# A change to a kernel

A Trainium2 kernel in raw Bass. Each change is traced through the code before it is run; then its result is given, and at the end why.

## The inputs

From the reference program:

~~~python
D_MODEL = 1024
BATCH = 1
SEQ = 256
DEPTH = 2
HEAD_DIM = 64
NA_HEADS = 8
DIFF_HEADS = 4
GQA_Q_HEADS = 8
GQA_KV_HEADS = 2
BRANCH_WIDTH = 512
N_BRANCHES = 3
D_FF = 2816
GRID_W = 64
NA_WIN_ROWS = 8
NA_WIN_COLS = 16
WINDOW = 128
BLOCK = 128
T5_BUCKETS = 32
T5_MAX_DIST = 128
T5_HEADS = DIFF_HEADS + GQA_Q_HEADS
NEG_INF = -1e30
EPS = 1e-6
PROJ_SPLITS = (
    NA_HEADS * HEAD_DIM, NA_HEADS * HEAD_DIM, NA_HEADS * HEAD_DIM,
    DIFF_HEADS * 2 * HEAD_DIM, DIFF_HEADS * 2 * HEAD_DIM, DIFF_HEADS * 2 * HEAD_DIM,
    GQA_Q_HEADS * HEAD_DIM, GQA_KV_HEADS * HEAD_DIM, GQA_KV_HEADS * HEAD_DIM,
)
W_IN_COLS = sum(PROJ_SPLITS)
PROJ_OFFSETS = tuple(sum(PROJ_SPLITS[:i + 1]) for i in range(len(PROJ_SPLITS) - 1))
DEPTH_2 = 1
CTX_LEN = 256
ATTN_HEADS = 8
ATTN_KV_HEADS = 2
GQA_GROUP = ATTN_HEADS // ATTN_KV_HEADS
RET_HEADS = 4
RET_QK_DIM = 64
RET_V_DIM = 128
ATTN_WIDTH = ATTN_HEADS * HEAD_DIM
RET_WIDTH = RET_HEADS * RET_V_DIM
PROJ_DIM = sum(PROJ_SIZES)
def setup_inputs(seed=0):
    out = dict(first_inputs(seed))
    for name, value in second_inputs(seed + 1).items():
        if name != "x":
            out[name + "_2"] = value
    return out
def setup_inputs(seed=0):
    import zlib
    import numpy as np
    out = dict(_drawn_inputs(seed))
    spreads = {}
    factors = {'b_gate': 8.0,
     'na_rpb': 3.671,
     'diff_subln_g': 3.543,
     'gqa_sink': 8.0,
     'b_ada_2': 5.007,
     'norm1_g_2': 3.627,
     'attn_q_norm_2': 8.0,
     'attn_k_norm_2': 8.0,
     'ret_gn_g_2': 5.542,
     'ret_gn_b_2': 8.0,
     'norm2_g_2': 3.077,
     'moe_b_grp_2': 8.0,
     'moe_b_exp_2': 7.673}
    for name, (base, spread) in spreads.items():
        noise = np.random.default_rng([zlib.crc32(name.encode()), seed]).standard_normal(out[name].shape)
        drawn = base * np.exp(spread * noise) if base else spread * noise
        out[name] = jnp.asarray(drawn.astype(out[name].dtype))
    for name, factor in factors.items():
        out[name] = (out[name] * factor).astype(out[name].dtype)
    return out
~~~

## The kernel

This version passes the check below. Parts that the changes do not touch are left out, as marked.

~~~python
import math
from contextlib import ExitStack
import numpy as np
import concourse.bass as bass
from concourse import mybir
ALU = mybir.AluOpType
ACT = mybir.ActivationFunctionType
F32 = mybir.dt.float32
FR = mybir.dt.float32r
U32 = mybir.dt.uint32
I32 = mybir.dt.int32
AX = mybir.AxisListType
P = 128
T = 256
TT = T // P
D = 1024
KD = D // P
# ... lines 18 to 20 left out
HD = 64
# ... lines 22 to 29 left out
SLOTS = 64
QUAD = 4
BLOCKS = -(-((T * TOP_K + EXPERTS * (SLOTS - 1)) // SLOTS) // QUAD) * QUAD
# ... lines 33 to 36 left out
ZONE = 4 * (2304 + 22 * 256 + 12 * 256 + 16 * 256 + 3072 + 4608 + 2048 + 1024)
# ... lines 38 to 42 left out
WORK = 4
CONST = {}
# ... lines 45 to 51 left out
CONST_KEPT = CONST_N - 1024
# ... lines 53 to 60 left out
def constants():
    c = np.zeros((P, CONST_N + 3 * P), np.float32)
    def put(name, a):
        at, n = CONST[name]
# ... lines 65 to 73 left out
    row, col = (t // 64).astype(np.float32), (t % 64).astype(np.float32)
# ... lines 75 to 189 left out
class Turns:
    def __init__(self):
        self.n = 0
    def bank(self):
        return WORK + self.n % WORK
# ... lines 195 to 197 left out
def build(nc, I, out):
    ctx = ExitStack()
    with ctx:
        def sb(name, shape, dt=F32):
            return ctx.enter_context(nc.sbuf_tensor(name, shape, dt))
        def ev(name):
            return ctx.enter_context(nc.semaphore(name))
        ps = ctx.enter_context(nc.psum_tensor("ps", [P, 8, 512], F32))
# ... lines 206 to 210 left out
        xT = sb("xT", [P, KD, T])
        mT = sb("mT", [P, KD, T])
        rs = sb("rs", [P, T])
        rstd = sb("rstd", [P, T])
        rstd_of = sb("rstd_of", [P, TT])
        C = sb("C", [P, CONST_KEPT])
        ones = sb("ones", [P, P])
        vec = sb("vec", [P, 256])
        eps = sb("eps", [P, 1])
# ... lines 220 to 222 left out
        sm = sb("sm", [P, 4, 2])
# ... lines 224 to 227 left out
        lamt = sb("lamt", [P, 8])
# ... lines 229 to 262 left out
        V, QK, yT, gT, Z, T5, S, PT, hh = zone(
            ("V", [P, TT, 1152], F32), ("QK", [P, 22, T], F32), ("yT", [P, 12, T], F32), ("gT", [P, 16, T], F32),
            ("Z", [P, NA_H, 6 * 64], F32), ("T5", [P, 12, 3 * P], F32), ("S", [P, 4, 2 * T], F32),
            ("PT", [P, 2, 2 * T], F32), ("hh", [P, KD, T], FR))
# ... lines 267 to 272 left out
        hT = zone(("gap", [P, ZONE // 4], F32), ("hT", [P, KD, T], F32))[1]
        h2h, h2l, XT, Sel, Sel_a, SelW, SelW_a, SelT, sgE, hidE, hidT, yS, \
            place, slot, blocks, scan, first, ring_zone = zone(
            ("h2h", [P, TT, D], FR), ("h2l", [P, TT, D], FR), ("XT", [P, 2, KD, QUAD * SLOTS], F32),
            ("Sel", [P, TT, 2 * P], FR), ("Sel_a", [P, TT, 2 * P], F32), ("SelW", [P, 2, TT, P], F32),
            ("SelW_a", [P, TT, P], F32), ("SelT", [P, 2, T], F32),
            ("sgE", [P, 512], F32), ("hidE", [P, 512], F32), ("hidT", [P, HIDDEN, P], F32), ("yS", [P, D], F32),
# ... lines 280 to 284 left out
        xtok = flat(mT[:, :, :]).rearrange("p (a n) -> p a n", a=TT)
        ctok = flat(gT[:, 0:8, :]).rearrange("p (a n) -> p a n", a=TT)
        otok = flat(mT[:, :, :]).rearrange("p (a n) -> p a n", a=TT)
# ... lines 288 to 303 left out
        tmpD = flat(mT[:, :, :])[:, 0:512]
        earlier, slot_no = moe_const[:, 0:P], moe_const[:, P:3 * P]
        def by_part(a, j):
            at = (j % 2) * 64
            return a[:, j // 2, :].rearrange("p (k m) -> p k m", k=KD)[:, :, at:at + 64]
        def const(name, rows=P):
            at, n = CONST[name]
            return C[0:rows, at:at + n]
        def col(name, k=0):
            return vec[:, VEC[name][0] + k:VEC[name][0] + k + 1]
        def cols(name):
# ... lines 315 to 320 stand in the diff
        t5_rep = nc.dram_tensor("t5_rep", (12, P, 512), F32, kind="Internal").ap()
        def load_na(queue, l):
            for half in range(2):
                first = l * NA_H * NA_SHIFTS * NA_ROW + (1 - half) * P + NA_SHIFTS - 1
                for h in range(NA_H):
                    src = bass.AP(tensor=na_rep.tensor, offset=first + h * NA_SHIFTS * NA_ROW,
# ... lines 327 to 329 left out
        mod_scr = nc.dram_tensor("mod_scr", (D,), F32, kind="Internal").ap()
# ... lines 331 to 343 left out
        sum_ready = ev("sum_of_squares_ready")
        part_ready = ev("partial_sums_ready")
# ... lines 346 to 351 left out
        sq_ready = ev("squares_ready")
# ... lines 353 to 413 left out
        selw_ready = ev("weighted_selection_ready")
        route_a = ev("route_arg")
        route_e = ev("route_exp")
        route = ev("route_ready")
        last_ready = ev("last_results_ready")
        last_norm = ev("last_norm_factor_ready")
# ... lines 420 to 426 stand in the diff
        ada_loaded = [ev(f"ada_loaded{i}") for i in range(2)]
        ada_used = ev("ada_used")
        plan = stream_plan()
        split_at = [i for i, piece in enumerate(plan) if piece[0] in SPLIT]
        split_no = {i: n for n, i in enumerate(split_at)}
        plain_no = {i: n for n, i in enumerate(i for i in range(len(plan)) if i not in split_no)}
# ... lines 433 to 435 left out
        def piece_place(i):
# ... lines 437 to 443 left out
            else:
                tile = (hl_place[:, :], flat(mT[:, :, :]), flat(hT[:, :, :]))[n - RING_OVER - RING_ZONE]
# ... lines 446 to 453 left out
        def piece_source(kind, key, c, half):
            if kind == "ffn_down":
                w = I["ffn_w_down"][key[0], key[1]]
                at = (2 * c + half) * P
                return w[at:at + P, :].rearrange("(k p) n -> p k n", p=P)
            if kind == "w_branch":
                return I["w_branch"][key, c // 4].rearrange("(k p) n -> p k n", p=P)[:, :, (c % 4) * 256:(c % 4 + 1) * 256]
            if kind in ("ffn_gate", "ffn_up"):
                w = I["ffn_w_gate" if kind == "ffn_gate" else "ffn_w_up"][key[0], key[1]]
            elif kind in ("moe_gate", "moe_up"):
                w = I["moe_w_gate_2" if kind == "moe_gate" else "moe_w_up_2"][0, bass.ds(key, 1)]
                return w.rearrange("o (p k) n -> p (o k) n", k=KD)[:, 4 * c:4 * c + 4, :]
            elif kind == "moe_down":
                w = I["moe_w_down_2"][0, bass.ds(key, 1)]
                return w.rearrange("o (p k) n -> p (o k) n", k=HIDDEN)[:, 2 * c:2 * c + 2, :]
            else:
                w = {"w_in": I["w_in"], "w_gate": I["w_gate"], "w_o": I["w_o"],
                     "w_in2": I["w_in_2"], "w_out2": I["w_out_2"]}[kind][key]
            return w.rearrange("(k p) n -> p k n", p=P)[:, 4 * half:4 * half + 4, c * 256:(c + 1) * 256]
        @block.sync
        def _(sp):
            due = Due()
            sp.dma_start(C[:, 0:P], I["consts"][:, 0:P]).then_inc(first_loads, 16)
            sp.dma_start(xtok, I["x"][0].rearrange("(a p) n -> p a n", p=P)).then_inc(xload, 16)
            sp.dma_start(vrow[0:48, 0, :], I["norm_g"].rearrange("l i (k p) -> (l i k) p", p=P)).then_inc(first_loads, 16)
            def spread(dst, src, n):
                row = bass.AP(tensor=src.tensor, offset=0, ap=[[0, P], [1, n]])
                sp.dma_start(dst, row).then_inc(loads, 16)
            def later_loads():
                sp.dma_start(C[:, P:CONST_KEPT], I["consts"][:, P:CONST_KEPT]).then_inc(loads, 16)
                sp.dma_start(PT[0:12, 1, :], I["consts"][0:12, CONST_KEPT + 512:CONST_N]).then_inc(loads, 16)
                sp.dma_start(bucket, I["consts"][0:32, CONST_KEPT:CONST_KEPT + 512]).then_inc(loads, 16)
                sp.dma_start(table[:, :], I["rel_bias_table"]).then_inc(loads, 16)
                spread(sink[:, :], I["gqa_sink"], 16)
                spread(lamrow, I["diff_lambda"], 512)
                spread(dec[:, 0:4], I["ret_decay_fwd_2"], 4)
                spread(dec[:, 4:8], I["ret_decay_bwd_2"], 4)
                spread(rb[:, 0:4], I["moe_b_grp_2"], 4)
                spread(rb[:, 8:40], I["moe_b_exp_2"], 32)
                sp.dma_start(WR[:, :, 0:4], I["moe_w_grp_2"][0].rearrange("(k p) n -> p k n", p=P)).then_inc(loads, 16)
                sp.dma_start(WR[:, :, 8:40], I["moe_w_exp_2"][0].rearrange("(k p) n -> p k n", p=P)).then_inc(loads, 16)
            def load_ada(u):
# ... lines 496 to 501 left out
                w = I["w_ada_2"][0].rearrange("(k p) n -> p k n", p=P)
                for half in range(2):
                    sp.dma_start(ada_w[ada_buffer(u)][:, half, :].rearrange("p (k n) -> p k n", k=4),
                                 w[:, 4 * half:4 * half + 4, u * 256:(u + 1) * 256])\
                        .then_inc(ada_loaded[ada_buffer(u)], 16)
            def first_experts(pieces):
                for n in pieces:
                    if n == RING_RAW:
# ... lines 510 to 515 stand in the diff
                        sp.wait_ge(x_turned, 1)
                    if n < RING_RAW:
                        last = max(moe_at - RAW + (slot - moe_at) % RAW for slot in (2 * n, 2 * n + 1))
                        sp.wait_ge(plain_used, plain_no[last] + 1)
                    kind, e, c, half = plan[moe_at + n]
                    src = piece_source(kind, e, c, half)
                    tile, loaded, _ = piece_place(moe_at + n)
                    sp.dma_start(tile.rearrange("p (k n) -> p k n", k=src.shape[1]), src).then_inc(loaded, 16)
            def stream(first, last):
                expert = {}
                for i in range(first, last):
# ... lines 527 to 549 left out
                    if plan[i] == ("w_in2", 0, CHUNK[ORDER[0]], 0):
                        sp.dma_start(moe_const[:, :], I["consts"][:, CONST_MOE:]).then_inc(moe_load, 16)
# ... lines 552 to 557 left out
                    if plan[i] == ("ffn_gate", (1, 1), 3, 0):
                        sp.dma_start(ctok, I["ctx_2"][0].rearrange("(a p) n -> p a n", p=P)).then_inc(cload, 16)
# ... lines 560 to 564 left out
            def repeat_rows(scratch, rows, n):
                return bass.AP(tensor=scratch.tensor, offset=0, ap=[[n, rows.shape[0]], [0, rows.shape[1]], [1, n]])
            def load_t5():
                sp.wait_ge(repeated, 32)
                sp.wait_ge(setup, 2)
                src = bass.AP(tensor=t5_rep.tensor, offset=P - 1, ap=[[511, P], [P * 512, 12], [1, 3 * P]])
# ... lines 571 to 575 left out
            sp.dma_start(pads, I["na_rpb"][:, :, 4:11, :]).then_inc(pad_load, 16)
# ... lines 577 to 597 left out
            for j in (0, 2, 1, 3):
                tt, q = j // 2, j % 2
                if tt == 0:
                    sp.wait_ge(otile, due(otile))
                else:
                    sp.wait_ge(otile_act, due(otile_act))
                sp.dma_start(out[0, tt * P:(tt + 1) * P, q * 512:(q + 1) * 512],
                                        otok[:, tt, q * 512:(q + 1) * 512]).then_inc(stored, 16)
            sp.wait_ge(stored, due(stored, 64))
        @block.tensor
        def _(pe):
# ... lines 609 to 611 left out
            def mm(o, lhsT, rhs, start, stop, then=None, **kw):
                ins = nc.tensor.matmul(o, lhsT, rhs, start=start, stop=stop, skip_group_check=True, **kw)
                if then is not None:
                    ins.then_inc(then, 1)
                elif st["pairs"]:
                    ins.then_inc(pair_used, st["pairs"])
                    st["pairs"] = 0
                elif st["ada"]:
                    ins.then_inc(ada_used, st["ada"])
                    st["ada"] = 0
                elif st["plain"]:
                    ins.then_inc(plain_used, st["plain"])
                    st["plain"] = 0
                return ins
            def keep_busy(bank, n):
                for _ in range(n):
                    mm(bank[:, 0:P], ones[:, :], ones[:, :], True, True)
# ... lines 629 to 632 left out
            def begin():
                if turns.n >= WORK:
                    pe.wait_ge(work_free, turns.n - WORK + 1)
# ... lines 636 to 653 left out
            def at(w, a, n=P):
# ... lines 655 to 675 left out
            def squares_by_strip():
                for k in range(KD):
                    if k % 2 == 0:
                        pe.wait_ge(sq_ready, due(sq_ready))
                    at = k % 4 * 32
                    mm(ps[at:at + 32, 0, 0:T], ones[:, 0:32], mT[:, k, :], k < 4, k >= 4,
                       then=sum_ready if k == KD - 1 else None)
            def squares_of_strips():
                pe.wait_ge(part_ready, due(part_ready))
# ... lines 685 to 717 left out
            def late_vectors():
# ... lines 719 to 721 left out
                nc.tensor.transpose(bank[:, 128:128 + VEC_B], vrow[0:VEC_B, 1, :],
                                    ident[0:VEC_B, 0:VEC_B]).then_inc(work_ready, 1)
# ... lines 724 to 776 left out
            nc.tensor.transpose(bank[:, 0:48], vrow[0:48, 0, :], ident[0:48, 0:48]).then_inc(work_ready, 1)
# ... lines 778 to 790 left out
            for l in range(DEPTH):
# ... lines 792 to 852 left out
                for s in range(MIX_STEPS):
# ... lines 854 to 903 left out
                    if s == NORM_SUMS:
                        pe.wait_ge(sq_ready, due(sq_ready))
# ... lines 906 to 951 left out
            def block_sums(bank):
                for k in range(KD):
                    if k % 2 == 0:
                        pe.wait_ge(sq_ready, due(sq_ready))
# ... lines 956 to 959 left out
            def side(kind, piece):
                n = 512 if piece in (0, 1, 4, 5) else 256
                if kind == "ss":
                    pe.wait_ge(sq_ready, due(sq_ready))
# ... lines 964 to 1051 left out
            def group_squares():
                bank = begin()
                for h in range(4):
                    if h % 2 == 0:
                        pe.wait_ge(sq_ready, due(sq_ready))
# ... lines 1057 to 1067 left out
            def logits_and_squares(b):
# ... lines 1069 to 1072 left out
                for k in (2 * b, 2 * b + 1):
                    at = k % 2 * 64
                    mm(ps[at:at + 64, 0, 0:T], WG[:, k, :], xT[:, k, :], k < 2, k >= KD - 2,
                       then=lg_ready if k == KD - 1 else None)
                pe.wait_ge(sq_ready, due(sq_ready))
                for k in (2 * b, 2 * b + 1):
                    at = k % 4 * 32
# ... lines 1080 to 1106 left out
            pe.wait_ge(part_ready, due(part_ready))
            for tt in range(TT):
                mm(ps[:, 1, tt:tt + 1], rs[:, tt * P:(tt + 1) * P], ones[:, 0:1], tt == 0, tt == 1,
                   then=sum_ready if tt else None)
# ... lines 1111 to 1115 left out
            for j in range(4):
                bank = begin()
                for f in range(4):
                    k = (j % 2) * 4 + f
                    ins = nc.tensor.transpose(bank[:, f * P:(f + 1) * P], hT[:, k, (j // 2) * P:(j // 2 + 1) * P], ident)
# ... lines 1121 to 1123 left out
            keep_busy(ps[:, WORK - 1, :], BUSY["route"])
# ... lines 1125 to 1128 left out
            mm(bank[:, n:3 * n], ones[:, :], flat(chosen[:, :, :]), False, False)
            mm(bank[:, 2 * n:3 * n], ones[:, :], chosen[:, 0, :], False, True, then=work_ready)
            turns.step()
            def gather(quad):
                if quad == 0:
                    keep_busy(ps[:, WORK - 1, :], BUSY["select"])
# ... lines 1135 to 1146 left out
            def turn_selection(pair):
                pe.wait_ge(selw_ready, pair // 2 + 1)
                bank = begin()
                for tt in range(TT):
                    ins = nc.tensor.transpose(bank[:, tt * P:(tt + 1) * P], SelW[:, pair % 2, tt, :], ident)
# ... lines 1152 to 1159 left out
            def hidden_product(kind, pair, x_idx=None):
                bank = begin()
                for j in range(2):
                    w = [take(kind) for e in range(2)]
                    for i in range(4):
                        k = 4 * j + i
                        for e in range(2):
                            if x_idx is not None and k % 2 + e == 0:
                                dve_did(x_idx - 3 + k // 2)
                            at = (pair % 2 * 2 + e) * SLOTS
                            mm(bank[e * SLOTS:(e + 1) * SLOTS, :], XT[:, pair // 2 % 2, k, at:at + SLOTS],
# ... lines 1171 to 1174 left out
            def turn_hidden():
                bank = begin()
                for c in range(HIDDEN):
                    ins = nc.tensor.transpose(bank[:, c * P:(c + 1) * P], hidE[:, c * P:(c + 1) * P], ident)
                ins.then_inc(work_ready, 1)
                return turns.step()
            def down_product():
# ... lines 1182 to 1185 left out
                for j in range(2):
                    w = [take("moe_down") for e in range(2)]
                    for c in (2 * j, 2 * j + 1):
                        for half in range(2):
                            at = (c % 2) * D + half * 512
                            for e in range(2):
                                mm(bank[half][e * SLOTS:(e + 1) * SLOTS, :], hidT[:, c, e * SLOTS:(e + 1) * SLOTS],
                                   w[e][:, at:at + 512], c == 0, c == HIDDEN - 1,
# ... lines 1194 to 1215 left out
                        turn_selection(pair + 1)
                    dve_did(t_idx)
                    y_idx = down_product()
                dve_did(y_idx)
                scatter(last // 2 - 1, 0, KD)
            experts(0, COMMON)
# ... lines 1222 to 1251 stand in the diff
            due = Due()
            turns = Turns()
            st = {"split": 0, "used": 0}
            def look():
                act.wait_ge(work_ready, turns.n + 1)
                return ps[:, turns.bank(), :]
            def halves(free=0, ahead=PAIRS - 1):
                while may_split(st["split"], st["used"], free, ahead):
# ... lines 1260 to 1265 left out
                    nc.scalar.activation(high, W[:, i % RAW, :], ACT.Copy).then_inc(high_ready, 1)
# ... lines 1267 to 1270 left out
            def round_and_square(gain, early=False, mixed=False):
                for b in range(4):
                    act.wait_ge(x_tiles, due(x_tiles))
                    for k in (2 * b, 2 * b + 1):
                        nc.scalar.activation(hh[:, k, :], xT[:, k, :], ACT.Copy, scale=gain(k)).then_inc(norm_h, 1)
# ... lines 1276 to 1283 left out
                for b in range(4):
                    nc.scalar.activation(mT[:, 2 * b:2 * b + 2, :], xT[:, 2 * b:2 * b + 2, :], ACT.Square)\
                        .then_inc(sq_ready, 1)
            def strips_out():
                act.wait_ge(sum_ready, due(sum_ready))
                nc.scalar.activation(rs[:, :], ps[:, 0, 0:T], ACT.Copy).then_inc(part_ready, 1)
            def root():
                act.wait_ge(sum_ready, due(sum_ready))
                nc.scalar.activation(rs[:, :], ps[:, 1, 0:T], ACT.Sqrt, bias=eps[:, :], scale=1.0 / (32 * D))\
                    .then_inc(rms, 1)
            def split_to(n):
                while st["split"] < n:
# ... lines 1296 to 1299 left out
                    nc.scalar.activation(high, W[:, i % RAW, :], ACT.Copy).then_inc(high_ready, 1)
                    st["split"] += 1
            def context_root():
                act.wait_ge(cload, 16)
                for tt in range(TT):
                    nc.scalar.activation(cT[:, 4 * tt:4 * tt + 4, :], ctok[:, tt, :].rearrange("p (a n) -> p a n", a=4),
                                         ACT.Square, accum_out=es[:, 0, tt:tt + 1]).then_inc(ctx_sums, 1)
                act.wait_ge(ctx_sums, TT)
                nc.scalar.activation(rc[:, 0, :], es[:, 0, :], ACT.Sqrt, bias=eps[:, :], scale=1.0 / D)\
                    .then_inc(ctx_root, 1)
            def round_context():
                for b in range(4):
                    act.wait_ge(work_free, turns.n + 1)
                    nc.scalar.activation(hc_h[:, 2 * b:2 * b + 2, :], cT[:, 2 * b:2 * b + 2, :], ACT.Copy)\
                        .then_inc(ctx_high, 1)
                    turns.step()
            def block_squares():
                nc.scalar.activation(rt[:, 2, 1:2], eps[:, :], ACT.Sqrt)
                for b in range(4):
                    act.wait_ge(x_tiles, due(x_tiles))
                    for k in (2 * b, 2 * b + 1):
                        nc.scalar.activation(nT[:, k, :], xT[:, k, :], ACT.Square, scale=col("final_g", k))
                    nc.scalar.activation(mT[:, 2 * b:2 * b + 2, :], xT[:, 2 * b:2 * b + 2, :], ACT.Square)\
                        .then_inc(sq_ready, 1)
                turns.step()
            def block_roots():
                bank = look()
                nc.scalar.activation(rstd[:, :], bank[:, T:2 * T], ACT.Sqrt, bias=eps_sq[:, :], scale=1.0 / (32 * D))\
                    .then_inc(rms, 1)
                nc.scalar.activation(rs[:, :], bank[:, 0:T], ACT.Sqrt, bias=eps[:, :], scale=1.0 / (32 * D))\
                    .then_inc(res_root, 1)
                turns.step()
            def round_modulated():
                for k in range(KD):
                    act.wait_ge(h_plain, due(h_plain))
                    nc.scalar.activation(hh[:, k, :], nT[:, k, :], ACT.Identity, bias=MOD[:, k, 0:1])\
                        .then_inc(norm_h, 1)
            def set_up():
                act.wait_ge(setup, due(setup, 2))
                nc.scalar.activation(lamt[:, 4:8], lamt[:, 0:4], ACT.Exp)
                nc.scalar.activation(dect[:, :], dect[:, :], ACT.Exp).then_inc(act_setup, 1)
                act.wait_ge(act_setup, due(act_setup))
                nc.scalar.activation(lf[:, :], dect[:, :], ACT.Ln, bias=1.0).then_inc(act_setup, 1)
# ... lines 1343 to 1373 left out
            def rows(tile, at, n, src):
                act.dma_start(vrow[at:at + n, tile, :], src).then_inc(loads, 16)
            rows(0, 48, 8, I["final_g"].rearrange("(k p) -> k p", p=P))
            rows(0, 56, 48, I["b_gate"].rearrange("l (k p) -> (l k) p", p=P))
            rows(0, 104, 2, I["diff_subln_g"])
            for half in range(2):
                act.dma_start(vrow[106:107, 0, half * 64:half * 64 + 64], I["attn_q_norm_2"]).then_inc(loads, 16)
                act.dma_start(vrow[107:108, 0, half * 64:half * 64 + 64], I["attn_k_norm_2"]).then_inc(loads, 16)
# ... lines 1382 to 1390 left out
            for l in range(DEPTH):
# ... lines 1392 to 1402 left out
                for s in range(MIX_STEPS):
                    if s < 24:
# ... lines 1405 to 1407 left out
                        if s >= 16:
                            h = s - 16
                            for q in range(TT):
                                nc.scalar.activation(es[:, b, q:q + 1], sink[:, l * 8 + h:l * 8 + h + 1], ACT.Exp,
                                                     bias=nm[:, b, q:q + 1])
                        for q in range(TT):
                            ins = nc.scalar.activation(S[:, b, q * T:(q + 1) * T], S[:, b, q * T:(q + 1) * T], ACT.Exp,
                                                       bias=nm[:, b, q:q + 1], accum_out=sm[:, b, q:q + 1])
                        ins.then_inc(exps, 1)
                        if s % 2 == 1:
                            act.wait_ge(gate_scaled, due(gate_scaled))
                            for f in range(2):
                                t = s - 1 + f
                                g = gT[:, (t // 8 % 2) * 8 + t % 8, :]
                                ins = nc.scalar.activation(g, g, ACT.Tanh, bias=bgh[:, l * 24 + t:l * 24 + t + 1],
                                                           scale=0.5)
                            ins.then_inc(gate_ready, 1)
                    if s == NORM_SUMS:
                        act.wait_ge(pv_free, 12 * l + 8)
                        nc.scalar.activation(QK[:, 0:4, :], yT[:, 4:8, :], ACT.Square).then_inc(sq_ready, 1)
                    if turned_head(s) is not None:
                        act.wait_ge(turned, due(turned))
                        nc.scalar.activation(PT[:, turned_head(s) % 2, :], ps[:, TURN_BANK, :], ACT.Copy)\
                            .then_inc(pt_ready, 1)
                    if s == NORM_SUMS:
                        act.wait_ge(dn_sums, due(dn_sums))
                        nc.scalar.activation(QK[:, 5, :], ps[:, PV_BANK, 0:T], ACT.Sqrt, bias=eps[:, :],
                                             scale=1.0 / P).then_inc(dn_root, 1)
                    j = merged_tile(s)
                    if j is not None and j >= 16:
                        act.wait_ge(m_ready, due(m_ready))
                        nc.scalar.activation(mix_h[:, j - 16, :], mT[:, j - 16, :], ACT.Copy).then_inc(mix_high, 1)
                    if s in MIX_SPLITS:
                        used(1, ahead=0)
                round_and_square(lambda k: col("norm_g", l * 24 + 16 + k), mixed=True)
# ... lines 1443 to 1448 left out
            def square(piece):
                n = 512 if piece in (0, 1) else 256
                evac_wait(idx[piece])
                nc.scalar.activation(S[:, piece % 2, 0:n], raw[:, piece, 0:n], ACT.Square).then_inc(sq_ready, 1)
            def side(kind, piece):
                if kind == "ss":
                    n = 512 if piece in (0, 1) else 256
                    bank = look()
                    nc.scalar.activation(PT[:, piece % 2, 0:n], bank[:, 0:n], ACT.Sqrt, bias=eps[:, :],
                                                 scale=1.0 / HD).then_inc(rms, 1)
                turns.step()
            def decay(h):
# ... lines 1461 to 1463 left out
                nc.scalar.activation(ctxd, dist, ACT.Exp, bias=lf256[:, h:h + 1], scale=lf[:, h:h + 1])
                nc.scalar.activation(tmpD.rearrange("p (a t) -> p a t", a=2), dist, ACT.Exp,
                                     bias=lf256[:, 4 + h:5 + h], scale=dect[:, 4 + h:5 + h])
                nc.scalar.activation(own, own, ACT.Exp).then_inc(dexp, 1)
            for p, g in enumerate(ORDER):
                if g >= 11:
                    bank = look()
                    nc.scalar.activation(S[:, TANH_AT[g], :], bank[:, 0:512], ACT.Tanh, scale=0.5)\
# ... lines 1472 to 1485 left out
            for s in range(19):
                if s < 16:
                    b = s % 4
                    act.wait_ge(smax, due(smax))
                    nc.scalar.activation(S[:, b, :], ps[:, 2 + s % 2, :], ACT.Exp, bias=nm[:, b, 0:1],
                                         accum_out=sm[:, b, 0:1]).then_inc(exps, 1)
                    turns.step()
                if 0 <= s - 1 < 16:
                    b = (s - 1) % 4
                    act.wait_ge(rc_ready, due(rc_ready))
                    nc.scalar.activation(S[:, b, :], S[:, b, :], ACT.Copy, scale=rc[:, b, 0:1]).then_inc(p_ready, 1)
# ... lines 1497 to 1501 left out
            nc.scalar.activation(rt[:, 2, 1:2], eps[:, :], ACT.Sqrt)
            for j in range(2):
                act.wait_ge(work_free, turns.n - 1 + j)
                nc.scalar.activation(mT[:, 4 + 2 * j:6 + 2 * j, :], mT[:, 2 * j:2 * j + 2, :], ACT.Square).then_inc(sq_ready, 1)
            bank = look()
            nc.scalar.activation(S[:, 0, 0:T], bank[:, 0:T], ACT.Sqrt, bias=eps[:, :], scale=1.0 / P).then_inc(rms, 1)
            turns.step(5)
            def scaled_x(k):
                nc.scalar.activation(hT[:, k, :], xT[:, k, :], ACT.Copy, scale=G1[:, 2, k:k + 1]).then_inc(h_ready, 1)
            for b in range(4):
                act.wait_ge(x2_ready, b + 1)
                nc.scalar.activation(mT[:, 2 * b:2 * b + 2, :], xT[:, 2 * b:2 * b + 2, :], ACT.Square)\
                    .then_inc(sq_ready, 1)
# ... lines 1515 to 1517 left out
            act.wait_ge(sum_ready, due(sum_ready))
            nc.scalar.activation(rs[:, :], ps[:, WORK + (turns.n + 3) % WORK, 0:T], ACT.Copy).then_inc(part_ready, 1)
            scaled_x(6)
            scaled_x(7)
            act.wait_ge(sum_ready, due(sum_ready))
            nc.scalar.activation(rstd_of[:, :], ps[:, 1, 0:TT], ACT.Sqrt, bias=eps[:, :],
                                 scale=1.0 / (32 * D)).then_inc(rms, 1)
            act.wait_ge(rtok_ready, 1)
            for j in range(4):
                bank = look()
                nc.scalar.activation(by_part(h2h, j), bank.rearrange("p (m k) -> p k m", k=KD), ACT.Copy,
                                     scale=rtok[:, j // 2:j // 2 + 1]).then_inc(norm_h, 1)
# ... lines 1530 to 1533 left out
            def experts(first, last):
                turns.step(4)
                for pair in range(first // 2, last // 2):
                    more = pair + 1 < last // 2
                    bank = look()
                    nc.scalar.activation(sgE[:, :], bank, ACT.Silu).then_inc(sg_ready, 1)
                    turns.step(3)
                    turns.step(pair == first // 2)
                    if more and pair % 2 == 1:
                        turns.step(4)
                    if more:
                        turns.step()
                    turns.step(2)
            experts(0, COMMON)
            act.wait_ge(table_ready, 1)
# ... lines 1549 to 1567 stand in the diff
            due = Due()
            turns = Turns()
            st = {"split": 0, "used": 0}
            v = nc.vector
            def take():
                dve.wait_ge(work_ready, turns.n + 1)
# ... lines 1574 to 1593 left out
            def low(k, gain):
                dve.wait_ge(norm_h, due(norm_h))
                v.scalar_tensor_tensor(out=hl[:, k, :], in0=xT[:, k, :], scalar=gain(k), in1=hh[:, k, :].bitcast(F32),
                                       op0=ALU.mult, op1=ALU.subtract).then_inc(h_ready, 1)
            def update(b, scale):
                dve.wait_ge(acc_ready, due(acc_ready))
                x2 = flat(xT[:, 2 * b:2 * b + 2, :])
                v.scalar_tensor_tensor(out=x2, in0=ps[:, b, :], scalar=scale, in1=x2,
                                       op0=ALU.mult, op1=ALU.add).then_inc(x_tiles, 1)
            def update_and_split(scale, gain):
                update(0, scale)
                update(1, scale)
                low(0, gain)
                low(1, gain)
                update(2, scale)
                low(2, gain)
                low(3, gain)
                update(3, scale)
                for k in range(4, KD):
                    low(k, gain)
            def update_mixed(scale, gain):
                for b in range(4):
                    update(b, scale)
# ... lines 1617 to 1622 left out
            def mixed_low(k):
                dve.wait_ge(mix_high, due(mix_high))
                v.tensor_tensor(mix_l[:, k, :], mT[:, k, :], mix_h[:, k, :].bitcast(F32), ALU.subtract)\
                    .then_inc(mix_low, 1)
            def norm_factor():
                dve.wait_ge(rms, due(rms))
                v.reciprocal(rstd[:, :], rs[:, :]).then_inc(rstd_ready, 1)
# ... lines 1630 to 1654 left out
            def modulate_context():
# ... lines 1656 to 1671 left out
                v.tensor_copy(rt[:, 1, 0:1], eps[:, :]).then_inc(lrow_ready, 1)
            def block_sums():
                bank = take()
                link(v.tensor_copy(rs[:, :], bank[:, 0:T]))
                give(v.scalar_tensor_tensor(out=rstd[:, :], in0=rs[:, :], scalar=EPS, in1=bank[:, T:2 * T],
                                            op0=ALU.mult, op1=ALU.add))
            def modulated():
# ... lines 1679 to 1682 left out
                for k in range(KD + 1):
                    if k < KD:
                        v.scalar_tensor_tensor(out=nT[:, k, :], in0=xT[:, k, :], scalar=G1[:, 0, k:k + 1],
# ... lines 1686 to 1691 left out
            def normed_residual(k):
                if k < 0:
                    dve.wait_ge(res_root, 1)
                    link(v.reciprocal(rs[:, :], rs[:, :]))
# ... lines 1696 to 1698 left out
            def residual(scale, waited=False):
# ... lines 1700 to 1716 left out
            def ada_columns(u):
                bank = take()
                bias = cols("b_ada")[:, 2 * u:2 * u + 2].rearrange("p (a n) -> p a n", n=1).to_broadcast([P, 2, 2])
                give(v.tensor_tensor(MOD[:, 2 * u:2 * u + 2, :], bank[:, 0:4].rearrange("p (a n) -> p a n", n=2),
                                     bias, ALU.add))
            def late_vectors():
# ... lines 1723 to 1726 left out
                for l in range(DEPTH):
                    scale = 1.0 - (0.8 - 0.6 * math.exp(-0.3 * l))
# ... lines 1729 to 1734 left out
                v.tensor_copy(rt[:, 1, 0:1], eps[:, :]).then_inc(t5r, 1)
# ... lines 1736 to 1800 left out
            v.memset(ones[:, :], 1.0).then_inc(setup, 1)
            link(v.memset(padt, 0.0))
            v.memset(eps_sq[:, :], EPS * EPS)
            v.memset(eps[:, :], EPS).then_inc(pad_ready, 1)
# ... lines 1805 to 1810 left out
            for b in range(4):
# ... lines 1812 to 1814 left out
                v.tensor_copy(rt[:, 0, b:b + 1], eps[:, :]).then_inc(x_tiles, 1)
# ... lines 1816 to 1819 left out
            for l in range(DEPTH):
# ... lines 1821 to 1824 left out
                for c in range(15):
# ... lines 1826 to 1836 left out
                    if c in (4, 5, 10, 11):
                        at = (c - 4) * 256 if c < 6 else 512 + (c - 10) * 256
# ... lines 1839 to 1850 left out
                    else:
                        tile = {0: 0, 1: 2, 2: 4, 3: 6, 6: 8, 7: 10, 8: 12, 9: 14, 12: 16, 13: 18}[c]
                        scale = HD ** -0.5 if c in (0, 1, 6, 7, 12, 13) else 1.0
                        give(v.scalar_tensor_tensor(out=QK[:, tile:tile + 2, :], in0=by_two(bank), scalar=scale,
                                                    in1=factor_by_two(), op0=ALU.mult, op1=ALU.mult))
                for s in range(MIX_STEPS):
# ... lines 1857 to 1873 left out
                    if j is not None:
# ... lines 1875 to 1878 left out
                        if branch == 0:
                            v.tensor_tensor(mT[:, i, :], bank[:, 0:T], g, ALU.mult).then_inc(merge_free, 1)
                            dve.wait_ge(merge_free, due(merge_free))
                        else:
                            v.tensor_tensor(rs[:, :], bank[:, 0:T], g, ALU.mult).then_inc(merge_free, 1)
# ... lines 1884 to 1988 left out
            for p, g in enumerate(ORDER):
# ... lines 1990 to 2002 left out
                elif g <= 10:
                    a = 2 if g in (7, 9) else 0
                    at = 0 if g in (7, 8) else 256
# ... lines 2006 to 2020 left out
            for s in range(19):
                if s < 16:
# ... lines 2023 to 2030 left out
                    v.tensor_copy(rt[:, 2, 0:1], eps[:, :]).then_inc(ret_a, 1)
                    if -1 <= s - RESIDUAL_AT - 1 < KD:
                        normed_residual(s - RESIDUAL_AT - 1)
                if 0 <= s - 1 < 16:
                    b = (s - 1) % 4
                    dve.wait_ge(exps, due(exps))
                    v.reciprocal(rc[:, b, 0:1], sm[:, b, 0:1]).then_inc(rc_ready, 1)
# ... lines 2038 to 2048 left out
            for j in range(2):
                v.tensor_copy(flat(mT[:, 2 * j:2 * j + 2, :]), ps[:, j, :]).then_inc(gn_ready, 1)
# ... lines 2051 to 2081 left out
            v.reciprocal(rtok[:, :], rstd_of[:, :]).then_inc(rtok_ready, 1)
# ... lines 2083 to 2165 left out
            def block_table():
# ... lines 2167 to 2191 left out
                row, far_row = rows[:, 0:BLOCKS], rows[:, BLOCKS:2 * BLOCKS]
# ... lines 2193 to 2198 left out
                link(v.scalar_tensor_tensor(out=far_row, in0=row, scalar=float(EXPERTS), in1=far_row,
                                            op0=ALU.is_ge, op1=ALU.mult))
                link(v.scalar_tensor_tensor(out=row, in0=row, scalar=float(EXPERTS), in1=row,
                                            op0=ALU.is_lt, op1=ALU.mult))
                v.tensor_copy(expert_of[:, 63:64], extra_upto[0:1, FIXED - 1:FIXED])
                link(v.tensor_tensor(expert_of[:, 0:BLOCKS], row, far_row, ALU.add))
                v.tensor_copy(rt[:, 3, 0:1], eps[:, :]).then_inc(table_ready, 1)
# ... lines 2206 to 2281 left out
            def experts(first, last):
# ... lines 2283 to 2287 left out
                for pair in range(first // 2, last // 2):
# ... lines 2289 to 2296 left out
                    v.tensor_tensor(hidE[:, :].rearrange("p (k m) -> p m k", k=HIDDEN), by_row(sgE[:, :]),
# ... lines 2298 to 2319 left out
                experts(COMMON, BLOCKS)
            for b in range(4):
                dve.wait_ge(acc_ready, accs + b + 1)
                for f in range(2):
                    k = 2 * b + f
                    ins = v.scalar_tensor_tensor(out=xT[:, k, :], in0=ps[:, b, f * T:(f + 1) * T],
# ... lines 2326 to 2342 stand in the diff
_NAMES = ["x", "w_in", "w_branch", "w_gate", "b_gate", "w_o", "norm_g", "final_g", "ffn_w_gate", "ffn_w_up",
          "ffn_w_down", "na_rpb", "diff_lambda", "diff_subln_g", "gqa_sink", "rel_bias_table", "c_2", "ctx_2",
          "c_ctx_2", "w_ada_2", "b_ada_2", "norm1_g_2", "w_in_2", "attn_q_norm_2", "attn_k_norm_2",
          "ret_decay_fwd_2", "ret_decay_bwd_2", "ret_gn_g_2", "ret_gn_b_2", "w_out_2", "norm2_g_2", "moe_w_grp_2",
          "moe_b_grp_2", "moe_w_exp_2", "moe_b_exp_2", "moe_w_gate_2", "moe_w_up_2", "moe_w_down_2",
          "final_norm_g_2"]
def kernel(**inputs):
# ... lines 2350 to 2358 left out
    out = nc.dram_tensor("out_0_dram", (1, T, D), F32, kind="ExternalOutput").ap()
# ... lines 2360 to 2362 left out
~~~

## The check

Each version is built for the chip and then run in the instruction-level simulator with its race detector on. The run must end, and the outputs must be finite and agree with the reference within bounds. A version can fail by a data race, a semaphore race, a deadlock, NaN or inf, wrong values, a read of memory that it has not written, or a refusal by the build. The simulator fills memory that was never written with NaN and refuses most reads of bytes that still belong to an earlier tile.

## Change 1, to the kernel above

~~~diff
--- before.py
+++ after.py
@@ -315,6 +315,7 @@
             at, n = VEC[name]
             return vec[:, at:at + n]
         ident, anti = const("ident"), const("anti")
+        final_rows = C[:, P:P + D]
         na_scr = nc.dram_tensor("na_scr", (DEPTH * NA_H * NA_ROWS, P), F32, kind="Internal").ap()
         t5_scr = nc.dram_tensor("t5_scr", (12, 512), F32, kind="Internal").ap()
         na_rep = nc.dram_tensor("na_rep", (DEPTH * NA_H, NA_SHIFTS, NA_ROW), F32, kind="Internal").ap()
@@ -420,7 +421,10 @@
         otile = ev("out_tile_ready")
         otile_act = ev("out_tile_of_scalar_ready")
         last_x = ev("last_x_tiles")
-        last_scaled = ev("last_x_scaled")
+        final_load = ev("final_gain_rows_load")
+        square_sums = ev("last_square_sums_ready")
+        row_squares = ev("last_row_squares_ready")
+        gained = ev("last_rows_gained")
         rows_ready = ev("last_rows_ready")
         std_ready = ev("last_root_ready")
         stored = ev("out_stored")
@@ -510,6 +514,8 @@
                         sp.wait_ge(pair_used, len(split_at))
                     if n == RING_OVER:
                         sp.wait_ge(m_ready, 2 * KD + 4)
+                        row = bass.AP(tensor=I["final_norm_g_2"].tensor, offset=0, ap=[[0, P], [1, D]])
+                        sp.dma_start(final_rows, row).then_inc(final_load, 16)
                     if n == RING_OVER + RING_ZONE - 1:
                         sp.wait_ge(lg_ready, 2)
                     if n == RING - 1:
@@ -1222,30 +1228,14 @@
             pe.wait_ge(table_ready, 1)
             with pe.If(pe.value_load(expert_of[0:1, 63:64], min_val=0, max_val=BLOCKS) > COMMON):
                 experts(COMMON, BLOCKS)
-            def last_squares(b):
+            for b in range(4):
                 pe.wait_ge(last_x, b + 1)
-                pe.wait_ge(sq_ready, due(sq_ready))
-                for k in (2 * b, 2 * b + 1):
-                    at = k % 4 * 32
-                    mm(ps[at:at + 32, 0, 0:T], ones[:, 0:32], mT[:, k, :], k < 4, k >= 4,
-                       then=sum_ready if k == KD - 1 else None)
-            def last_rows(b):
-                pe.wait_ge(last_scaled, b + 1)
-                for k in (2 * b, 2 * b + 1):
-                    for tt in range(TT):
+                for tt in (1, 0):
+                    for k in (2 * b, 2 * b + 1):
                         ins = nc.tensor.transpose(ps[:, WORK + 2 * tt + k // 4, (k % 4) * P:(k % 4 + 1) * P],
-                                                  hT[:, k, tt * P:(tt + 1) * P], ident)
-                        if k == KD - 1:
-                            ins.then_inc(rows_ready, 1)
-            for b in range(4):
-                last_squares(b)
-                if b < 3:
-                    last_rows(b)
-            pe.wait_ge(part_ready, due(part_ready))
-            for tt in range(TT):
-                mm(ps[:, 1, tt:tt + 1], rs[:, tt * P:(tt + 1) * P], ones[:, 0:1], tt == 0, tt == 1,
-                   then=last_ready if tt else None)
-            last_rows(3)
+                                                  xT[:, k, tt * P:(tt + 1) * P], ident)
+                    if b % 2 == 1:
+                        ins.then_inc(rows_ready, 1)
             assert st["taken"] == len(plan)
         @block.scalar
         def _(act):
@@ -1549,19 +1539,19 @@
             with act.If(act.value_load(expert_of[0:1, 63:64], min_val=0, max_val=BLOCKS) > COMMON):
                 experts(COMMON, BLOCKS)
             nc.scalar.activation(lamt[:, 4:5], eps[:, :], ACT.Sqrt)
-            for b in range(4):
-                act.wait_ge(last_x, b + 1)
-                nc.scalar.activation(mT[:, 2 * b:2 * b + 2, :], xT[:, 2 * b:2 * b + 2, :], ACT.Square)\
-                    .then_inc(sq_ready, 1)
-            act.wait_ge(sum_ready, due(sum_ready))
-            nc.scalar.activation(rs[:, :], ps[:, 0, 0:T], ACT.Copy).then_inc(part_ready, 1)
-            act.wait_ge(last_ready, 1)
-            nc.scalar.activation(rstd_of[:, :], ps[:, 1, 0:TT], ACT.Sqrt, bias=eps[:, :], scale=1.0 / (32 * D))\
+            for half in range(2):
+                for tt in (1, 0):
+                    act.wait_ge(rows_ready, 2 * half + 2 - tt)
+                    nc.scalar.activation(sgE[:, :], ps[:, WORK + 2 * tt + half, :], ACT.Square,
+                                         accum_out=sm[:, 2 * half + tt, 0:1]).then_inc(row_squares, 1)
+                    act.wait_ge(row_squares, 2 * half + 2 - tt)
+            act.wait_ge(square_sums, 1)
+            nc.scalar.activation(rstd_of[:, :], rstd_of[:, :], ACT.Sqrt, bias=eps[:, :], scale=1.0 / D)\
                 .then_inc(std_ready, 1)
-            act.wait_ge(rows_ready, 2)
             act.wait_ge(last_norm, 1)
             for q in range(2):
-                nc.scalar.activation(otok[:, 1, q * 512:(q + 1) * 512], ps[:, WORK + 2 + q, :], ACT.Copy,
+                act.wait_ge(gained, q + 1)
+                nc.scalar.activation(otok[:, 1, q * 512:(q + 1) * 512], otok[:, 1, q * 512:(q + 1) * 512], ACT.Copy,
                                      scale=lamt[:, 1:2]).then_inc(otile_act, 1)
         @block.vector
         def _(dve):
@@ -2326,17 +2316,20 @@
                                                  scalar=MOD[:, 40 + k, 0:1], in1=xT[:, k, :],
                                                  op0=ALU.mult, op1=ALU.add)
                 ins.then_inc(last_x, 1)
-                dve.wait_ge(last_x, b + 1)
-                for k in (2 * b, 2 * b + 1):
-                    ins = v.tensor_scalar(hT[:, k, :], xT[:, k, :], col("final2", k), None, ALU.mult)
-                ins.then_inc(last_scaled, 1)
+            dve.wait_ge(final_load, 16)
+            for q in range(2):
+                dve.wait_ge(row_squares, 2 * q + 1)
+                v.tensor_tensor(otok[:, 1, q * 512:(q + 1) * 512], ps[:, WORK + 2 + q, :],
+                                final_rows[:, q * 512:(q + 1) * 512], ALU.mult).then_inc(gained, 1)
+            dve.wait_ge(row_squares, 4)
+            v.tensor_tensor(rstd_of[:, :], sm[:, 0:2, 0], sm[:, 2:4, 0], ALU.add).then_inc(square_sums, 1)
             dve.wait_ge(std_ready, 1)
             v.reciprocal(lamt[:, 0:TT], rstd_of[:, :]).then_inc(last_norm, 1)
-            dve.wait_ge(rows_ready, 2)
             dve.wait_ge(last_norm, 1)
             for q in range(2):
-                v.tensor_scalar(otok[:, 0, q * 512:(q + 1) * 512], ps[:, WORK + q, :], lamt[:, 0:1], None, ALU.mult)\
-                    .then_inc(otile, 1)
+                v.scalar_tensor_tensor(out=otok[:, 0, q * 512:(q + 1) * 512], in0=ps[:, WORK + q, :],
+                                       scalar=lamt[:, 0:1], in1=final_rows[:, q * 512:(q + 1) * 512],
+                                       op0=ALU.mult, op1=ALU.mult).then_inc(otile, 1)
         @block.gpsimd
         def _(pool):
             pass
~~~

### Trace

1. Hunks in order.
 - Alias `final_rows = C[:, P:P + D]`, columns 128 to 1151.
 - Semaphores: `last_scaled` goes; `final_load`, `square_sums`, `row_squares` and `gained` come.
 - Sync: at piece `RING_OVER`, a broadcast DMA of `final_norm_g_2` into `final_rows`.
 - Tensor: squares and row sums go; `xT` is transposed instead of `hT`, into banks 4 to 7, with `rows_ready` incremented inside the `tt` loop, now when `b % 2 == 1`.
 - Scalar: Square from PSUM into `sgE` with sums in `sm`, root in place on `rstd_of`, final scaling in place on `otok[:, 1]`.
 - Vector: the write of scaled `hT` goes; gain multiply, sum of halves, and a fused scale-and-gain for `otok[:, 0]` come.

2. Alias: does it hit the identity that the transposes read? `sp.dma_start(C[:, 0:P], ...)` fetches the first 128 columns ahead of the first transposes, and those transposes use `ident` while the rest of `C` loads later. That fits `ident` in columns 0 to 127, outside 128 to 1151. The exact `CONST` table is left out, as is `CONST_N`, from which `CONST_KEPT` is computed, so the upper bound cannot be added up.

3. Are constants in columns 128 to 1151 still live when the DMA starts? The wait in front is `sp.wait_ge(m_ready, 2 * KD + 4)`, which is 20. The first block's two layers account for 8 tiles each, since Scalar waits `m_ready` per `mT` tile there, leaving 4 for the second block. Printed uses of geometry constants, such as `dist` in `decay`, come before the second block's 19-step attention loop. `decay` ends in `dexp`, a signal for consumers. The MoE tables `earlier` and `slot_no` are in `moe_const`, a separate tile. No printed reader of `C` beyond `ident` follows; any reader in left-out lines cannot be checked.

4. DMA: the source AP `[[0, P], [1, D]]` has the form of `spread`, 128 partitions of 1024 contiguous floats, destination [128, 1024]. The `if n == RING_OVER` branch fires once for that piece, so `final_load` reaches 16. Vector waits `final_load, 16` before either read of `final_rows`. Only one DMA feeds that semaphore, so a partial count of 16 cannot be met by another.

5. Tensor loop. For b=0, after `last_x` 1: tt=1 writes k=0,1 to bank 4+2+0=6; tt=0 writes bank 4; no increment. For b=1: k=2,3 to bank 6, `rows_ready` 1; then bank 4, `rows_ready` 2. For b=2: banks 7 and 5. For b=3: bank 7, `rows_ready` 3; bank 5, `rows_ready` 4. The `if` sits in the `tt` body, so four increments result. The Trainium skill's TensorE page says matmuls complete in program order, so each count covers both blocks of its half.

6. Does removing the wait on `sq_ready` free Tensor to overwrite work banks that Scalar still reads? Scalar's expert read is `activation(sgE, bank, ACT.Silu).then_inc(sg_ready, 1)`. Vector consumes `sgE` in the `hidE` product, and that data leads through `hidT` and the down product to the accumulators. Vector passes `acc_ready` and only then raises `last_x`. Thus the Silu read precedes `last_x` 1 through data. The intervening wait lines are partly left out, though they carry this chain for the unchanged experts too. Vector's own evacuations stand before `last_x` in its queue.

7. Scalar loop, `2 * half + 2 - tt`: (0,1) gives 1, (0,0) gives 2, (1,1) gives 3, (1,0) gives 4. Banks `WORK + 2*tt + half` are 6, 4, 7, 5, matching step 5 in order. While Scalar reads bank 6, Tensor may write bank 4 or later 7 and 5, never 6 again. Each Square writes all of `sgE`; the wait on `row_squares` after each orders the write-after-write. The earlier read of `sgE` by Vector lies before `last_x`.

8. Sums: `sm[:, 2*half+tt, 0:1]` puts tt=0 in rows 0 and 2, tt=1 in 1 and 3. Vector adds `sm[:, 0:2, 0]` and `sm[:, 2:4, 0]`, both [128, 2], giving one sum per tt. `accum_out` is used without zeroing in the attention code on the same tile, so it stores a fresh sum. The scale changes from 1/(32*D) to 1/D because the 32-column strip replication is gone; the arithmetic agrees.

9. Can Vector and Scalar collide on a PSUM bank? Vector waits `row_squares` 1, then reads bank 6, which Scalar has finished; it waits for 3, then reads bank 7. Banks 4 and 5 are read after `row_squares` 4. Simultaneous accesses therefore lie in different banks, as the Trainium skill's PSUM page demands. `tensor_tensor` and `scalar_tensor_tensor` take only one PSUM tensor each, also within its rule.

10. Does `otok[:, 1]`, the upper half of `mT`, still hold expert weights when Vector writes it? `mT` is a ring tile read by Tensor, but accumulators are complete by `acc_ready`, and `row_squares` 1 comes later still. The removed Scalar squares were the former late writers of `mT`, so no reader is deprived. Scalar then waits `gained, q + 1` and `last_norm` before scaling in place with identical input and output slices. Sync stores on `otile` and `otile_act`, two increments each, against j order 0, 2, 1, 3.

11. Root chain: Vector adds into `rstd_of` and raises `square_sums`; Scalar roots in place and raises `std_ready`; Vector takes the reciprocal into `lamt[:, 0:2]` and both sides wait `last_norm`. Scalar's warm-up writes `lamt[:, 4:5]`, a different column. Vector needs `row_squares` 1, 3, 4, all raised before Scalar asks for `square_sums`; Scalar asks for `gained` after Vector raised it. No cycle appears.

12. Values: bank column (k%4)*128+p of half k//4 is model column 128k+p, so `final_rows[:, q*512...]` lines up. Output is x times gain times reciprocal root, in either order of multiplication. `final_load` and the new counters have one producer each. `last_ready` remains declared and idle; three more semaphores net, the total being unseen.

13. Weighing: the riskiest access is the DMA over `C[:, 128:1152]`, held by `sp.wait_ge(m_ready, 2 * KD + 4)`; its closure depends partly on unseen constant users. Everything printed is ordered and numerically consistent. The forecast is a pass, with that overwrite as the residual doubt.

Verdict before the run: it passes the check (chance of passing: 80 in 100).

### Result

The version passed the check. It also gave the right result on a Trainium2 chip.

## Why change 1 passed

A near version failed with a data race:

~~~text
PsumBankConflict: PSUM bank conflict (core 0): Activation READ(ps) and the earlier DVE READ(ps) both use PSUM bank 6, partitions 0-31, and nothing orders them: the earlier instruction is DVE instruction #2000 and engine Activation is only synchronized with DVE instructions through #1995.
Prior Instruction I-22971 : DVE TensorTensor wait:S[last_rows_ready]>=2 out=[dt.float32@mT_set+1024:[[2048, 128], [1, 512]]] in=[dt.float32@ps_set+3072:[[4096, 128], [1, 512]], dt.float32@C_set+128:[[1612, 128], [1, 512]]] op=AluOpType.mult  update:S[last_rows_gained]++1
[cut]
~~~

From that version to this one:

~~~diff
--- before.py
+++ after.py
@@ -1231,5 +1231,5 @@
             for b in range(4):
                 pe.wait_ge(last_x, b + 1)
-                for tt in range(TT):
+                for tt in (1, 0):
                     for k in (2 * b, 2 * b + 1):
                         ins = nc.tensor.transpose(ps[:, WORK + 2 * tt + k // 4, (k % 4) * P:(k % 4 + 1) * P],
@@ -1541,9 +1541,9 @@
             nc.scalar.activation(lamt[:, 4:5], eps[:, :], ACT.Sqrt)
             for half in range(2):
-                for tt in range(TT):
-                    act.wait_ge(rows_ready, 2 * half + tt + 1)
+                for tt in (1, 0):
+                    act.wait_ge(rows_ready, 2 * half + 2 - tt)
                     nc.scalar.activation(sgE[:, :], ps[:, WORK + 2 * tt + half, :], ACT.Square,
                                          accum_out=sm[:, 2 * half + tt, 0:1]).then_inc(row_squares, 1)
-                    act.wait_ge(row_squares, 2 * half + tt + 1)
+                    act.wait_ge(row_squares, 2 * half + 2 - tt)
             act.wait_ge(square_sums, 1)
             nc.scalar.activation(rstd_of[:, :], rstd_of[:, :], ACT.Sqrt, bias=eps[:, :], scale=1.0 / D)\
@@ -2319,5 +2319,5 @@
             dve.wait_ge(final_load, 16)
             for q in range(2):
-                dve.wait_ge(rows_ready, 2 * q + 2)
+                dve.wait_ge(row_squares, 2 * q + 1)
                 v.tensor_tensor(otok[:, 1, q * 512:(q + 1) * 512], ps[:, WORK + 2 + q, :],
                                 final_rows[:, q * 512:(q + 1) * 512], ALU.mult).then_inc(gained, 1)
~~~

The easiest place to break was bank 6, and then bank 7, where Scalar and Vector both read the same transposed rows of `tt` = 1. Scalar squares `ps[:, WORK + 2 * tt + half, :]`, and Vector multiplies `ps[:, WORK + 2 + q, :]` by `final_rows`. The line that keeps it right is `dve.wait_ge(row_squares, 2 * q + 1)`. Scalar squares banks 6, 4, 7, 5 in that order, so counts 1 and 3 mean that the Squares of banks 6 and 7 have completed.

The near version had `dve.wait_ge(rows_ready, 2 * q + 2)`. That waits only for Tensor's transposes and does not order Vector against Scalar. Its message names a Scalar read and a Vector TensorTensor read, the latter at ps+3072, which is bank 6 (6 × 512), with `S[last_rows_ready]>=2`.

The rule comes from the message and from the Trainium skill's PSUM page: two engines on one bank and quadrant at once collide, reads against reads included. The swap to `(1, 0)` makes the odd counts stand for the banks that Vector reads. The Vector reads of banks 4 and 5 stand behind `dve.wait_ge(row_squares, 4)`.

The trace in hindsight. The forecast was right. Step 9 decided it, with the bank order 6, 4, 7, 5 from step 7.

Step 13 ranked the DMA over `C` as the riskiest access; the near version broke instead at bank 6, which step 9 had closed. Step 2 rested on the left-out `CONST` table and `CONST_N`. The message's row step of 1612 for `C` settles the upper bound, since columns 128 to 1151 end before it. Step 3 rested on left-out readers of `C`, step 6 on left-out waits, and step 12 left the semaphore total open. The simulator pass and, separately, the correct chip result show no harm from these in the runs made.

To carry over. When a change makes two engines read one PSUM bank and quadrant, check that what the second waits on shows the first reader complete and not only the producer, and, where it is the first reader's count, that the count matches the order in which the first reader visits the banks.
